# A change to a kernel

A Trainium2 kernel in raw Bass. Each change is traced through the code before it is run; then its result is given, and at the end why.

## The inputs

From the reference program:

~~~python
D_MODEL = 1024
BATCH = 1
SEQ = 256
DEPTH = 2
MLA_HEADS = 8
MLA_NOPE = 64
MLA_ROPE = 32
MLA_QK = MLA_NOPE + MLA_ROPE
MLA_V = 64
Q_LORA = 384
KV_LORA = 256
ROPE_THETA = 10000.0
Q_BLOCK = 128
MLA_WIDTH = MLA_HEADS * MLA_V
HG_HEADS = 4
HG_DK = 128
HG_DV = 128
HG_CHUNK = 32
HG_KW = HG_HEADS * HG_DK
HG_WIDTH = HG_HEADS * HG_DV
D_FF = -(-8 * D_MODEL // (3 * 256)) * 256
NORM_EPS = 1e-6
IN_SPLITS = (Q_LORA, KV_LORA, MLA_ROPE, HG_KW, HG_KW, HG_WIDTH, HG_WIDTH, D_MODEL, D_MODEL)
D_IN = sum(IN_SPLITS)
HEAD_DIM = 64
N_ATTN_HEADS = 8
N_KV_HEADS = 2
GQA_GROUP = N_ATTN_HEADS // N_KV_HEADS
ATTN_WIDTH = N_ATTN_HEADS * HEAD_DIM
KV_WIDTH = N_KV_HEADS * HEAD_DIM
ROPE_DIM = HEAD_DIM // 4
ROPE_THETA_2 = 500000.0
DILATED_PATTERNS = ((128, 1), (512, 4), (2048, 16))
ATTN_BLOCK = 128
SSM_HEAD_DIM = 64
SSM_HEADS = 16
SSM_INNER = SSM_HEADS * SSM_HEAD_DIM
SSM_GROUPS = 2
D_STATE = 128
CONV_WIDTH = 4
CHUNK = 128
CONV_CH = SSM_INNER + 2 * SSM_GROUPS * D_STATE
def setup_inputs(seed=0):
    out = dict(first_inputs(seed))
    for name, value in second_inputs(seed + 1).items():
        if name != "x":
            out[name + "_2"] = value
    return out
def setup_inputs(seed=0):
    import zlib
    import numpy as np
    out = dict(_drawn_inputs(seed))
    spreads = {}
    factors = {'mla_norm_cq': 8.0,
     'mla_norm_ckv': 8.0,
     'mla_q_norm': 8.0,
     'mla_k_norm': 8.0,
     'hg_out_norm': 3.833,
     'conv_b_2': 5.426,
     'ssm_norm_2': 14.013,
     'norm_ffn_2': 3.865,
     'final_norm_2': 8.146}
    for name, (base, spread) in spreads.items():
        noise = np.random.default_rng([zlib.crc32(name.encode()), seed]).standard_normal(out[name].shape)
        drawn = base * np.exp(spread * noise) if base else spread * noise
        out[name] = __import__('jax').numpy.asarray(drawn.astype(out[name].dtype))
    for name, factor in factors.items():
        out[name] = (out[name] * factor).astype(out[name].dtype)
    return out
~~~

## The kernel

This version passes the check below. Parts that the changes do not touch are left out, as marked.

~~~python
import math
from contextlib import ExitStack
import numpy as np
import concourse.bass as bass
from concourse import mybir
F32 = mybir.dt.float32
F32R = mybir.dt.float32r
I32 = mybir.dt.int32
U8 = mybir.dt.uint8
ALU = mybir.AluOpType
ACT = mybir.ActivationFunctionType
AX = mybir.AxisListType
P = 128
T = 256
NT = T // P
D = 1024
KD = D // P
DEPTH = 2
FF = 2816
FW = 256
FSTEPS = FF // FW
RING = 6
SLOT = 1024
QL, KVL, RA = 384, 256, 32
HA, NOPE, DQK, DV = 8, 64, 96, 64
# ... lines 26 to 28 left out
HB, HKV, DB = 8, 2, 64
RB = 16
SH, SP, SI, SN = 16, 64, 1024, 128
# ... lines 32 to 40 left out
M_X, M_CQ, M_CKV, M_QK, M_HG, M_Y, M_H, RS = 0, 2, 4, 8, 40, 48, 50, 64
# ... lines 42 to 45 left out
        self.k, self.layer = 0, None
    def begin(self, layer):
        self.layer = layer
    def mark(self, name=None):
        self.k += 1
        if name is not None:
            self.table[self.layer, name] = self.k
        return self.sem, 1
    def slot(self, what, g):
        self.k += 1
        self.table[what, g] = self.k
        return self.sem, 1
    def of(self, what, g):
        return self.sem, (self.old[what, g] if self.old else 1)
    def at(self, layer, name):
        return self.sem, (self.old[layer, name] if self.old else 1)
    def now(self, layer):
        return self.sem, self.k
class Chunk:
    def __init__(self, name, weight, rows, col, ncols, nk, ktiles, stat, tile0, wide=False):
        self.name, self.weight, self.rows, self.col, self.ncols = name, weight, rows, col, ncols
        self.ktiles, self.stat, self.tile0, self.wide = ktiles, stat, tile0, wide
# ... lines 68 to 88 left out
    turned = whole("hf")
# ... lines 90 to 95 left out
    spare = whole("gate1") + whole("gate2") + whole("gate3")
# ... lines 97 to 117 left out
def plan_b():
    ch = {}
    def add(*args, **kw):
# ... lines 121 to 144 left out
        self.slot_no, self.turn, self.before, self.pair, self.pair_turn = {}, {}, {}, {}, {}
# ... lines 146 to 204 left out
OPERANDS = (
# ... lines 206 to 217 left out
LOOK = RING - 1
LAYERS = [(block, l) for block in range(2) for l in range(DEPTH)]
BASE, SLOTS = {}, []
for _layer in LAYERS:
    BASE[_layer] = len(SLOTS)
# ... lines 223 to 226 left out
for _g, (_layer, _s) in enumerate(SLOTS):
    LANDED[_g % RING] += 32 if ORD[_layer[0]].is_gate_up(_s) else 16
    LANDINGS.append(LANDED[_g % RING])
def build(nc, A, out, table):
    ctx = ExitStack()
    with ctx:
        def sb(name, shape, dt=F32):
            return ctx.enter_context(nc.sbuf_tensor(name, shape, dt))
# ... lines 235 to 242 stand in the diff
        w_hi = sb("w_hi", [P, RING, SLOT], F32R)
        w_lo = sb("w_lo", [P, RING, SLOT], F32R)
        gains = sb("gains", [P, D])
        gcol = sb("gcol", [P, 2, KD])
        gqk = sb("gqk", [P, 2])
        const = sb("const", [P, C_END])
        masks = sb("masks", [P, 6, 32], U8)
# ... lines 250 to 252 left out
        small = sb("small", [P, 208])
        halves = sb("halves", [P, 2])
        epsilons = sb("epsilons", [P, 32])
        ssm = sb("ssm", [P, 352])
        rows = sb("rows", [P, P])
        conv = sb("conv", [P, 60])
        arena = sb("arena", [P, 26112])
# ... lines 260 to 266 stand in the diff
        def carve(at, *shape):
            v = arena[:, at:at + int(np.prod(shape))]
            names = "abcd"[:len(shape)]
            if len(shape) == 1:
                return v
            return v.rearrange(f"p ({' '.join(names)}) -> p {' '.join(names)}",
                               **{c: s for c, s in zip(names[1:], shape[1:])})
        hrow = carve(0, NT, D)
        xdump = carve(2048, NT, D)
# ... lines 276 to 281 stand in the diff
        zq = carve(6144, NT, 512)
        zf = carve(7168, NT, 512)
        vh = carve(8192, NT, 512)
        sg = carve(9216, NT, 512)
        QK = carve(10240, NT, 16, DQK)
        hQ, hK, hP, hR = (carve(18432 + 1024 * i, 1024) for i in range(4))
        AT = carve(22528, HG, 3, P)
# ... lines 289 to 320 left out
        PE, AC, DV_, PO = (Progress(nc, ctx, n, table) for n in
                           ("tensor_steps", "scalar_steps", "vector_steps", "gpsimd_steps"))
        by = {"act": AC, "dve": DV_}
        x_in = [sem(f"x_half{half}_loaded") for half in range(2)]
# ... lines 325 to 328 left out
        landed = [sem(f"weights_landed{r}") for r in range(RING)]
# ... lines 330 to 350 left out
        def bc(ap, shape):
            return ap.to_broadcast(shape)
# ... lines 353 to 360 left out
        def _(sp):
            def x_half(half):
                cols = slice(half * 512, half * 512 + 512)
# ... lines 364 to 396 left out
            def ffn_load(layer, s, kind, i, q):
# ... lines 398 to 402 left out
                if kind == "gu":
                    dst = place.rearrange("p (k u n) -> p k u n", k=2, u=2)
# ... lines 405 to 449 left out
        def _(pe):
# ... lines 451 to 485 left out
                        st, tile = (stat["st"], k) if k < 4 else (stat["h"], k - 4)
# ... lines 487 to 613 left out
            def shared_a(layer, name, kind, i):
# ... lines 615 to 629 left out
                elif kind == "G":
# ... lines 631 to 635 left out
                    for n in range(HG * NT // 2 if i < 2 else HG * NT):
                        tile = n * P
                        for r in range(4 if i < 6 else 2):
                            own = slice(tile + 32 * r, tile + 32 * r + 32)
                            out_ = b[32 * r:32 * r + 32, n * 32:n * 32 + 32]
                            if i < 2:
                                own = slice(own.start + i * 512, own.stop + i * 512)
                                mm = pe.matmul(b[32 * r:32 * r + 32, n * 64:n * 64 + 64], hK[:, own],
                                               twice[:, :, own], start=True, stop=True)
                            elif i < 6:
                                mm = pe.matmul(out_, keys[:, own], queries[:, own], start=True, stop=True)
                            elif i == 6:
                                left, right = (slice(tile + 64 * r + 32 * u, tile + 64 * r + 32 * u + 32) for u in range(2))
                                mm = pe.matmul(b[64 * r:64 * r + 32, n * 32:n * 32 + 32], keys[:, left],
                                               queries[:, right], start=True, stop=True)
                            else:
                                mm = pe.matmul(b[32 * r:32 * r + 32, n * 64:n * 64 + 64], keys[:, own],
                                               queries[:, tile + 64:tile + P], start=True, stop=True)
                    mm.then_inc(*PE.mark(name))
                elif name == "GX":
                    pe.wait_ge(*DV_.at(layer, "X8"))
                    b = bank_of(layer, name)
                    for hd in range(HG):
                        mm = pe.matmul(b[:, hd * P:(hd + 1) * P], X[:, 0, hd * T:hd * T + P],
                                       X[:, 0, hd * T + P:hd * T + T], start=True, stop=True)
                    mm.then_inc(*PE.mark(name))
                elif kind == "oH":
# ... lines 663 to 666 left out
                    for hd in range(HG):
                        cols = slice(hd * P, (hd + 1) * P)
                        if i == 0:
                            mm = pe.matmul(b[:, cols], AT[:, hd, 0, :], vh[:, 0, cols], start=True, stop=True)
                        else:
                            pe.matmul(b[:, cols], AT[:, hd, 2, :], vh[:, 0, cols], start=True, stop=False)
                            mm = pe.matmul(b[:, cols], AT[:, hd, 1, :], vh[:, 1, cols], start=False, stop=True)
# ... lines 674 to 685 left out
            def shared_b(layer, name, kind, i):
# ... lines 687 to 694 left out
                elif kind == "xT":
                    pe.wait_ge(*AC.at(layer, f"xb{i // 2}.t1"))
                    transposes(layer, name, [xd[:, t, k * P:(k + 1) * P] for k in (2 * i, 2 * i + 1)
                                             for t in range(NT)])
                elif kind == "xsT":
                    pe.wait_ge(*AC.at(layer, f"conv_silu{i % 2}"))
                    t, half = i // 2, i % 2
# ... lines 702 to 708 left out
                elif name == "cs":
# ... lines 710 to 714 left out
                    for t in range(NT):
                        for r0 in (0, 32):
                            mm = pe.matmul(b[r0:r0 + 32, 64 + t * P:64 + (t + 1) * P], ssm[:, 144 + 16 * t:176 + 16 * t],
                                           tri, start=True, stop=True)
                    mm.then_inc(*PE.mark(name))
                elif kind == "cr":
# ... lines 721 to 724 left out
                    banks = [bank_of(layer, f"cr{i + k}") for k in range(2)]
                    for k in range(2):
                        for u in range(2):
                            hd = 2 * (i + k) + u
                            mm = pe.matmul(banks[k][:, u * T:(u + 1) * T], bc(head_row[:, hd:hd + 1], [P, P]),
                                           csT[:, :], start=True, stop=True)
                        mm.then_inc(*PE.mark(f"cr{i + k}"))
                elif kind == "y":
# ... lines 733 to 736 left out
                    for u in range(2):
                        hd = 2 * i + u
                        E = Ex[PAIRS.index(i) % 3][:, u, :]
                        cols = slice(hd * SP, (hd + 1) * SP)
# ... lines 741 to 743 left out
                        mm = pe.matmul(b[:, at:at + SP], E[:, 2 * P:3 * P], xs[:, 1, cols], start=False, stop=True)
                    mm.then_inc(*PE.mark(name))
                elif kind == "ssT":
                    pe.wait_ge(*DV_.at(layer, f"ys{i // 2}"))
                    transposes(layer, name, [ys[:, t, k * P:(k + 1) * P] for k in (2 * i, 2 * i + 1)
                                             for t in range(NT)])
                else:
                    raise ValueError(name)
# ... lines 752 to 792 stand in the diff
                    r = g % RING
                    pe.wait_ge(*AC.of("hi", g))
                    if first_use:
                        pe.wait_ge(*AC.at(layer, f"fT{i}"))
                    for dst, tile, t, first, last, cols in cells:
                        high(dst, stat["st"], tile, t, w_hi[:, r, cols], first)
                    pe.wait_ge(*DV_.of("lo", g))
                    for dst, tile, t, first, last, cols in cells:
                        cross(dst, stat["st"], tile, t, w_lo[:, r, cols])
                    if first_use:
                        pe.wait_ge(*DV_.at(layer, f"fT{i}"))
# ... lines 804 to 813 stand in the diff
                        down_sweep(g, 10, down_cells(g, 10, (0,), (t,)), t == 0)
                        down_sweep(g + 1, 10, down_cells(g + 1, 10, (0,), (t,))).then_inc(*PE.mark(f"x_half{t}"))
                        mm = down_sweep(g, 10, down_cells(g, 10, (1,), (t,)))
                        if t:
                            mm.then_inc(*PE.slot("used", g))
                        mm = down_sweep(g + 1, 10, down_cells(g + 1, 10, (1,), (t,)))
                        mm.then_inc(*(PE.slot("used", g + 1) if t else PE.mark("x_row0")))
                def last_down(g):
                    down_sweep(g, 10, down_cells(g, 10, (0,)), True)
                    down_sweep(g + 1, 10, down_cells(g + 1, 10, (0,))).then_inc(*PE.mark("x_half"))
                    down_sweep(g, 10, down_cells(g, 10, (1,))).then_inc(*PE.slot("used", g))
                    down_sweep(g + 1, 10, down_cells(g + 1, 10, (1,), (0,))).then_inc(*PE.mark("x_tile"))
                    if layer != LAYERS[-1]:
                        after = LAYERS[LAYERS.index(layer) + 1]
                        PE.begin(after)
                        shared(after, "nT0")
                        shared(after, "nT1")
# ... lines 831 to 850 stand in the diff
                    last_down(g + 6)
            for layer in LAYERS:
                PE.begin(layer)
                for item in ORD[layer[0]].plan:
                    if item[0] == "slot":
                        run_slot(layer, item[1], item[2])
# ... lines 857 to 862 left out
        def _(act):
            split = [0]
            def split_until(layer, n):
                n = min(BASE[layer] + n, TOTAL)
                for g in range(split[0], n):
                    act.wait_ge(*landed_at(g))
                    if g >= RING:
                        act.wait_ge(*PE.of("used", g - RING))
                    w = words(g)
                    act.activation(w_hi[:, g % RING, 0:w], w_raw[:, g % RING, 0:w], ACT.Copy)\
                        .then_inc(*AC.slot("hi", g))
                split[0] = max(split[0], n)
# ... lines 875 to 878 left out
            def wait_product(layer, name):
                o = ORD[layer[0]]
                end = o.chunk_end(name)
                split_until(layer, end + LOOK)
                act.wait_ge(*PE.of("used", BASE[layer] + end - 1))
                pair = o.pair[name]
                return acc[2 * pair], acc[2 * pair + 1]
# ... lines 886 to 893 stand in the diff
                    split_until(layer, max(i, 1))
                    act.wait_ge(*PE.at(layer, name))
                    b = misc[ORD[layer[0]].turn[name] % 4]
                elif kind == "nT" and (i < 2 or layer[0] == 1):
                    split_until(layer, 3)
                    act.wait_ge(*PE.at(layer, name))
                    b = misc[ORD[layer[0]].turn[name] % 4]
                else:
                    b = wait_bank(layer, name)
                for k in range(2):
                    act.activation(h_hi[:, 2 * i + k, :], b[:, k * T:(k + 1) * T], ACT.Copy,
                                   scale=gcol[:, kind == "mT", 2 * i + k:2 * i + k + 1])\
                        .then_inc(*AC.mark(f"hi.{name}"))
            def inv(layer, kind, t):
                c = {"x": RS + M_X, "x/2": RS + M_H, "y": RS + M_Y}[kind] + t
                return small[:, c:c + 1]
# ... lines 910 to 914 left out
            def softmax(layer, g):
# ... lines 916 to 920 left out
                for i in range(n):
# ... lines 922 to 924 left out
                    scale = small[:, r:r + 1] if block == 0 else float(DB) ** -0.5
# ... lines 926 to 928 left out
            def turned_weights(layer, g):
                b = wait_bank(layer, f"PT{g}")
                if g >= 2:
                    act.wait_ge(*PE.at(layer, f"O{g - 2 if layer[0] == 0 else (g - 2) // 2 * 2}"))
                act.activation(PTx[layer[0]][:, g % 2, :], b[:, :], ACT.Copy).then_inc(*AC.mark(f"PT{g}"))
            def weighed(layer, g):
                tile, step, n, t = weighed_cells(layer[0], g)
                b = wait_bank(layer, f"O{g}")
                act.activation(st_hi[:, tile:tile + step * (n - 1) + 1:step, t * P:(t + 1) * P],
# ... lines 938 to 967 stand in the diff
                banks = wait_product(layer, name)
                n = ORD[layer[0]].chunks[name].ncols
                for t in range(NT):
                    scale = 1.0 if rms is None else inv(layer, rms, t)
                    act.activation(dst(t), banks[t][:, 0:n], func, scale=scale).then_inc(*AC.mark(f"{name}.t{t}"))
            def body_a(layer):
# ... lines 974 to 986 left out
                act.wait_ge(*PO.at(layer, "r.nT"))
                for i in range(2):
                    copy_product(layer, f"mla{i}", lambda t: zm[:, t, 336 * i:336 * i + 336], rms="x")
                act.wait_ge(*AC.now(layer))
                for t in range(NT):
                    act.activation(sq[:, 0, 0:4, :].rearrange("p a b -> p (a b)"), zm[:, t, 0:QL], ACT.Square, scale=QL ** -0.5,
                                   accum_out=small[:, M_CQ + t:M_CQ + t + 1]).then_inc(*AC.mark())
# ... lines 994 to 996 left out
                    act.wait_ge(*AC.now(layer))
# ... lines 998 to 1004 left out
                for i in range(2):
                    banks = wait_product(layer, f"ukv{i}")
# ... lines 1007 to 1012 left out
                for t in range(NT):
                    src = zm[:, t, QL + KVL:].rearrange("p (a d) -> p a d", a=1)
                    act.activation(QK[:, t, 8:16, NOPE:DQK], bc(src, [P, 8, RA]), ACT.Copy).then_inc(*AC.mark("kpe"))
                act.wait_ge(*AC.now(layer))
# ... lines 1017 to 1020 left out
                for i in range(2):
                    b = wait_bank(layer, f"hqT{i}")
                    act.activation(hQ[:, 512 * i:512 * i + 512], b[:, :], ACT.Copy).then_inc(*AC.mark(f"hqT{i}"))
# ... lines 1024 to 1029 left out
                banks = wait_product(layer, "hg")
# ... lines 1031 to 1076 left out
            def body_b(layer):
# ... lines 1078 to 1085 left out
                banks = wait_product(layer, "q")
# ... lines 1087 to 1095 left out
                def channels(i):
# ... lines 1097 to 1101 left out
                    for k in (2 * i, 2 * i + 1):
                        act.activation(cv[:, k, :], b[:, (k % 2) * T:(k % 2 + 1) * T], ACT.Identity,
                                       scale=conv[:, 36 + k:37 + k], bias=conv[:, 48 + k:49 + k])\
# ... lines 1105 to 1115 left out
                def group_squares(g):
                    act.wait_ge(*DV_.at(layer, f"ysz{g}"))
                    for t in range(NT):
                        c = M_HG + 2 * g + t
                        act.activation(zs[:, t, 512 * g:512 * g + 512], ys[:, t, 512 * g:512 * g + 512], ACT.Square,
                                       scale=(SI // 2) ** -0.5,
                                       accum_out=small[:, c:c + 1]).then_inc(*AC.mark(f"ms.s{g}"))
                def decays(hp):
# ... lines 1124 to 1128 left out
                    E = Ex[j % 3]
# ... lines 1130 to 1176 left out
                for t in range(NT):
                    act.activation(zs[:, t, 0:512], acc[2 * ORD[1].pair["z0"] + t][:, :], ACT.Silu,
                                   scale=inv(layer, "x", t)).then_inc(*AC.mark(f"z0.t{t}"))
# ... lines 1180 to 1207 left out
            act.activation(early[:, :], halves[:, 0:1], ACT.Copy).then_inc(loaded_table, 1)
# ... lines 1209 to 1216 left out
            def final_square(t, half):
                v = slice(half * 512, half * 512 + 512)
                c = 2 * t + half
                act.wait_ge(*DV_.at(LAYERS[-1], f"x_ffn{2 * half + t}"))
                act.activation(xdump[:, t, v], x[:, t, v], ACT.Square, scale=D ** -0.5,
                               accum_out=small[:, c:c + 1]).then_inc(fin_ms, 1)
# ... lines 1223 to 1234 left out
        def _(dve):
            split = [0]
            def split_until(layer, n):
                n = min(BASE[layer] + n, TOTAL)
                for g in range(split[0], n):
                    dve.wait_ge(*AC.of("hi", g))
                    w = words(g)
                    dve.tensor_tensor(w_lo[:, g % RING, 0:w], w_raw[:, g % RING, 0:w],
                                      w_hi[:, g % RING, 0:w].bitcast(F32), ALU.subtract)\
                        .then_inc(*DV_.slot("lo", g))
                split[0] = max(split[0], n)
# ... lines 1246 to 1249 left out
            def wait_product(layer, name):
                o = ORD[layer[0]]
                end = o.chunk_end(name)
                split_until(layer, end + LOOK)
                dve.wait_ge(*PE.of("used", BASE[layer] + end - 1))
                pair = o.pair[name]
                return acc if o.chunks[name].wide else acc[2 * pair:2 * pair + 2]
            def operand(layer, name):
                where, tile, n, scale = OPERANDS[layer[0]][name]
# ... lines 1259 to 1267 stand in the diff
                    split_until(layer, max(i, 1))
                else:
                    split_until(layer, 3 if kind == "nT" else ORD[layer[0]].before["misc", name] + LOOK)
                b = misc[ORD[layer[0]].turn[name] % 4]
                dve.wait_ge(*AC.at(layer, f"hi.{name}"))
                for k in range(2):
                    dve.scalar_tensor_tensor(out=h_lo[:, 2 * i + k, :], in0=b[:, k * T:(k + 1) * T],
                                             scalar=gcol[:, kind == "mT", 2 * i + k:2 * i + k + 1],
                                             in1=h_hi[:, 2 * i + k, :].bitcast(F32), op0=ALU.mult,
                                             op1=ALU.subtract).then_inc(*DV_.mark(name))
            def row_max(layer, g):
# ... lines 1279 to 1289 left out
                dve.wait_ge(*DV_.now(layer))
                dve.tensor_reduce(small[:, 128 + c:128 + c + n], v, AX.X, ALU.max).then_inc(*DV_.mark())
                dve.wait_ge(*DV_.now(layer))
# ... lines 1293 to 1300 left out
            def normal_weights(layer, g):
# ... lines 1302 to 1304 left out
                dve.reciprocal(small[:, 176 + c:176 + c + n], small[:, 160 + c:160 + c + n]).then_inc(*DV_.mark())
                dve.wait_ge(*DV_.now(layer))
                v = Sx[block][g % 4].rearrange("p (h k) -> p h k", h=n)
                r = small[:, 176 + c:176 + c + n].rearrange("p (h a) -> p h a", a=1)
                dve.tensor_tensor(v, v, bc(r, [P, n, keys]), ALU.mult).then_inc(*DV_.mark(f"pn{g}"))
            def weighed(layer, g):
                tile, step, n, t = weighed_cells(layer[0], g)
                dve.wait_ge(*AC.at(layer, f"hi.O{g}"))
                b = misc[ORD[layer[0]].turn[f"O{g}"] % 4]
                hi, lo = (v[:, tile:tile + step * (n - 1) + 1:step, t * P:(t + 1) * P] for v in stat["st"])
                dve.tensor_tensor(lo, b[:, 0:n * P].rearrange("p (k q) -> p k q", k=n), hi.bitcast(F32),
                                  ALU.subtract).then_inc(*DV_.mark(f"O{g}"))
            def rotate(layer, x1, x2, cos, sin, scratch, name):
                a, b_, c, d = scratch
                for dst, u, v in ((a, x1, cos), (b_, x2, sin), (c, x1, sin), (d, x2, cos)):
                    dve.tensor_tensor(dst, u, v, ALU.mult).then_inc(*DV_.mark())
                dve.wait_ge(*DV_.now(layer))
                dve.tensor_tensor(x1, a, b_, ALU.subtract).then_inc(*DV_.mark())
                dve.tensor_tensor(x2, c, d, ALU.add).then_inc(*DV_.mark(name))
            def residual(layer, banks, names):
# ... lines 1325 to 1330 stand in the diff
                r = small[:, RS + t:RS + t + 1]
                dve.scalar_tensor_tensor(out=r, in0=small[:, 2 * t:2 * t + 1], scalar=EPS_B,
                                         in1=small[:, 2 * t + 1:2 * t + 2], op0=ALU.add, op1=ALU.add)\
                    .then_inc(fin_sum, 1)
            def link(ins):
                ins.then_inc(chain, 1)
# ... lines 1337 to 1351 left out
            def rope_angles():
# ... lines 1353 to 1360 left out
                for dst, quarter in ((angs, 0.0), (wrap, 0.25)):
# ... lines 1362 to 1365 left out
                    for part in tau_parts:
                        link(dve.scalar_tensor_tensor(out=dst, in0=turns_, scalar=-part, in1=dst, op0=ALU.mult,
                                                      op1=ALU.add))
                    if quarter:
                        link(dve.tensor_scalar(dst, dst, math.pi / 2, None, ALU.add))
                    last = dve.tensor_scalar(dst, dst, 3.1415925, -3.1415925, ALU.min, ALU.max)
                    if quarter:
                        last.then_inc(angles_in, 1)
                    else:
# ... lines 1375 to 1430 stand in the diff
                    DV_.begin(layer)
            def level(layer, i):
                h = 1 << (i - 1)
                Q, K, D1, R, Y = (v.rearrange("p (b u h) -> p b u h", u=2, h=h)
                                  for v in (hQ, hK, hP, hR, X[:, i % 2, :]))
                if i == 1:
# ... lines 1437 to 1439 left out
                dve.wait_ge(*PO.at(layer, f"D{i - 1}"))
# ... lines 1441 to 1444 left out
            def body_a(layer):
                l = layer[1]
                dve.wait_ge(*norms_at(layer))
                for i in range(0 if layer == LAYERS[0] else 2, 4):
                    norm_operand(layer, f"nT{i}")
                    if layer == LAYERS[0] and i == 1:
                        dve.wait_ge(lb_T, 2)
                        dve.tensor_copy(gcol[:, 1, :], acc[3][:, 8:16]).then_inc(gcol_0, 1)
# ... lines 1453 to 1455 left out
                        dve.tensor_tensor(lbw[:, 4:8], lbw[:, 4:8], lbw[:, 8:12], ALU.subtract).then_inc(shifted, 1)
                split_until(layer, ORD[0].chunk_end("mla1") + LOOK)
                dve.wait_ge(*par_at(layer))
                dve.wait_ge(*PO.at(layer, "r.c"))
# ... lines 1460 to 1478 left out
                for hd in range(HG):
                    cols = slice(hd * T, (hd + 1) * T)
                    lb, om = lbs[:, l, hd:hd + 1], lbc[:, l, hd:hd + 1]
                    dve.tensor_scalar(hP[:, cols], hP[:, cols], om, lb, ALU.mult, ALU.add).then_inc(*DV_.mark())
                    dve.tensor_scalar(hK[:, cols], hK[:, cols], om, None, ALU.mult).then_inc(*DV_.mark())
# ... lines 1484 to 1513 left out
                for i in range(8):
# ... lines 1515 to 1529 left out
                    cells = near.rearrange("p h t q -> p (h t) q")
# ... lines 1531 to 1533 left out
                    if i < 2:
                        half = cells[:, 4 * i:4 * i + 4, :]
# ... lines 1536 to 1596 left out
            def body_b(layer):
# ... lines 1598 to 1705 left out
                def weighted_decays(hp):
                    E = Ex[PAIRS.index(hp) % 3]
# ... lines 1708 to 1843 left out
    rows, low = np.arange(P)[:, None], np.float32(-1e30)
    scale_b = float(DB) ** -0.5
    for tile, at, keys in ((0, 0, P), (1, P, T)):
# ... lines 1847 to 1852 left out
    inv = (1.0 / (np.float32(10000.0) ** (np.arange(0, RA, 2, dtype=np.float32) / RA))).astype(np.float32)
# ... lines 1854 to 1897 left out
~~~

## The check

Each version is built for the chip and then run in the instruction-level simulator with its race detector on. The run must end, and the outputs must be finite and agree with the reference within bounds. A version can fail by a data race, a semaphore race, a deadlock, NaN or inf, wrong values, a read of memory that it has not written, or a refusal by the build. The simulator fills memory that was never written with NaN and refuses most reads of bytes that still belong to an earlier tile.

## Change 1, to the kernel above

~~~diff
--- before.py
+++ after.py
@@ -235,8 +235,8 @@
         def sem(name):
             return ctx.enter_context(nc.semaphore(name))
         x = sb("x", [P, NT, D])
-        h_hi = sb("h_hi", [P, KD, T], F32R)
-        h_lo = sb("h_lo", [P, KD, T], F32R)
+        h_both = sb("h_both", [P, KD, 2, T], F32R)
+        h_hi, h_lo = h_both[:, :, 0, :], h_both[:, :, 1, :]
         st_hi = sb("st_hi", [P, 5, T], F32R)
         st_lo = sb("st_lo", [P, 5, T], F32R)
         w_raw = sb("w_raw", [P, RING, SLOT])
@@ -260,7 +260,8 @@
         csT = sb("csT", [P, T], F32R)
         head_row = sb("head_row", [P, SH], F32R)
         acc = [ctx.enter_context(nc.psum_tensor(f"acc{i}", [P, 512], F32)) for i in range(4)]
-        misc = [ctx.enter_context(nc.psum_tensor(f"misc{i}", [P, 512], F32)) for i in range(4)]
+        misc_all = ctx.enter_context(nc.psum_tensor("misc", [P, 4, 512], F32))
+        misc = [misc_all[:, i, :] for i in range(4)]
         ident = const[:, C_ID:C_ID + P]
         tri = const[:, C_TRI:C_TRI + P]
         stat = {"h": (h_hi, h_lo), "st": (st_hi, st_lo)}
@@ -276,6 +277,10 @@
         warm = carve(8192, P)
         f_silu = carve(4096, NT, FW)
         f_act = carve(4608, NT, FW)
+        f_low = (carve(5120, 2, T), carve(5632, 2, T))
+        f_gate = carve(6144, 2, T)
+        f_up = carve(6656, 2, T)
+        r_row = carve(7168, T)
         gate = carve(0, NT, 2048)
         zm = carve(4096, NT, 672)
         X = carve(4096, 2, 1024)
@@ -752,41 +757,61 @@
             def feed_forward(layer):
                 o = ORD[layer[0]]
                 base = BASE[layer] + o.ffn0
-                def gate_up(g, i, behind, between=None):
-                    pe.wait_ge(*DV_.at(layer, behind))
-                    banks = acc[2 * o.pair["wo0"]:2 * o.pair["wo0"] + 2] if i == 0 else misc[2:4]
+                def gate_up(g):
+                    pe.wait_ge(*DV_.at(layer, "wo0.t1"))
+                    banks = acc[2 * o.pair["wo0"]:2 * o.pair["wo0"] + 2]
                     for q in range(4):
-                        if between is not None and q == 2:
-                            turn(between)
-                        if i == 0 and q == 1:
+                        if q == 1:
                             shared(layer, "mT2")
                             shared(layer, "mT3")
                         cells = [(banks[t][:, :], 2 * q + kk, t, q == 0 and kk == 0, q == 3 and kk == 1,
                                   slice(kk * 512, kk * 512 + 512)) for kk in range(2) for t in range(NT)]
                         r = (g + q) % RING
                         pe.wait_ge(*AC.of("hi", g + q))
-                        if i == 0:
-                            pe.wait_ge(*AC.at(layer, f"hi.mT{q}"))
+                        pe.wait_ge(*AC.at(layer, f"hi.mT{q}"))
                         for dst, tile, t, first, last, cols in cells:
                             high(dst, stat["h"], tile, t, w_hi[:, r, cols], first)
                         pe.wait_ge(*DV_.of("lo", g + q))
                         for dst, tile, t, first, last, cols in cells:
                             cross(dst, stat["h"], tile, t, w_lo[:, r, cols])
-                        if i == 0:
-                            pe.wait_ge(*DV_.at(layer, f"mT{q}"))
+                        pe.wait_ge(*DV_.at(layer, f"mT{q}"))
                         for dst, tile, t, first, last, cols in cells:
                             mm = low(dst, stat["h"], tile, t, w_hi[:, r, cols], last)
                         mm.then_inc(*PE.slot("used", g + q))
-                def turn(i):
-                    pe.wait_ge(*DV_.at(layer, f"f{i}"))
+                def gate_up_turned(g, behind, between=None):
+                    pe.wait_ge(*DV_.at(layer, behind))
+                    for q in range(4):
+                        if between is not None and q == 2:
+                            between()
+                        cells = [(misc[n], 2 * q + kk, slice(kk * 512 + n * P, kk * 512 + n * P + P))
+                                 for kk in range(2) for n in range(4)]
+                        r = (g + q) % RING
+                        pe.wait_ge(*AC.of("hi", g + q))
+                        for bank, tile, cols in cells:
+                            pe.matmul(bank[:, :], w_hi[:, r, cols], h_both[:, tile, :, :].rearrange("p u t -> p (u t)"),
+                                      start=tile == 0, stop=False)
+                        pe.wait_ge(*DV_.of("lo", g + q))
+                        for bank, tile, cols in cells:
+                            mm = pe.matmul(bank[:, T:2 * T], w_lo[:, r, cols], h_hi[:, tile, :], start=False,
+                                           stop=tile == KD - 1)
+                        mm.then_inc(*PE.slot("used", g + q))
+                def turn_first():
+                    spare = acc[2 * o.pair["wo1"]:2 * o.pair["wo1"] + 2]
+                    pe.wait_ge(*DV_.at(layer, "wo1.t1"))
+                    pe.wait_ge(*PO.at(layer, "r.mT"))
+                    for t in range(NT):
+                        c = RS + M_Y + t
+                        tr = pe.transpose(spare[1][:, t * P:(t + 1) * P], bc(small[:, c:c + 1], [P, P]), ident)
+                    tr.then_inc(*PE.mark("r_row"))
+                    pe.wait_ge(*DV_.at(layer, "f0"))
                     for kk in range(2):
                         for t in range(NT):
                             at = kk * T + t * P
-                            tr = pe.transpose(misc[0][:, at:at + P], f_act[:, t, kk * P:(kk + 1) * P], ident)
-                    tr.then_inc(*PE.mark(f"fT{i}"))
+                            tr = pe.transpose(spare[0][:, at:at + P], f_act[:, t, kk * P:(kk + 1) * P], ident)
+                    tr.then_inc(*PE.mark("fT0"))
                 def down_cells(g, i, halves, tiles=range(NT)):
                     q = (g - base) % 2
-                    return [(acc[2 * half + t][:, :], q + (2 if i == 10 else 0), t, i == 0 and q == 0,
+                    return [(acc[2 * half + t][:, :], q + 2 * (i % 2), t, i == 0 and q == 0,
                              i == 10 and q == 1, slice(half * 512, half * 512 + 512))
                             for half in halves for t in tiles]
                 def down_sweep(g, i, cells, first_use=False):
@@ -804,10 +829,8 @@
                     for dst, tile, t, first, last, cols in cells:
                         mm = low(dst, stat["st"], tile, t, w_hi[:, r, cols], last)
                     return mm
-                def down(g, i, between=None):
+                def down(g, i):
                     for q in range(2):
-                        if between is not None and q == 1:
-                            turn(between)
                         down_sweep(g + q, i, down_cells(g + q, i, range(2)), q == 0).then_inc(*PE.slot("used", g + q))
                 def last_rows(g):
                     for t in range(NT):
@@ -831,20 +854,17 @@
                         PE.begin(layer)
                     down_sweep(g + 1, 10, down_cells(g + 1, 10, (1,), (1,))).then_inc(*PE.slot("used", g + 1))
                 g = base
-                gate_up(g, 0, behind="wo0.t1")
-                gate_up(g + 4, 1, behind="mT3", between=0)
-                pe.wait_ge(*DV_.at(layer, "wo1.t1"))
+                gate_up(g)
+                gate_up_turned(g + 4, "mT3", between=turn_first)
                 pe.wait_ge(*DV_.at(layer, "f0"))
+                pe.wait_ge(*DV_.at(layer, "r_row"))
                 down(g + 8, 0)
-                turn(1)
                 g += 10
-                for i in range(2, FSTEPS - 1):
-                    gate_up(g, i, behind=f"f{i - 1}")
+                for i in range(2, FSTEPS):
+                    gate_up_turned(g, f"up{i - 1}")
                     down(g + 4, i - 1)
-                    turn(i)
                     g += 6
-                gate_up(g, FSTEPS - 1, behind=f"f{FSTEPS - 2}")
-                down(g + 4, FSTEPS - 2, between=FSTEPS - 1)
+                g -= 6
                 if layer == LAYERS[-1]:
                     last_rows(g + 6)
                 else:
@@ -886,8 +906,8 @@
             def operand(layer, name):
                 where, tile, n, scale = OPERANDS[layer[0]][name]
                 b = wait_bank(layer, name)
-                dst = stat[where][0][:, tile:tile + n, :].rearrange("p k t -> p (k t)")
-                act.activation(dst, b[:, 0:n * T], ACT.Copy, scale=scale).then_inc(*AC.mark(f"hi.{name}"))
+                act.activation(stat[where][0][:, tile:tile + n, :], b[:, 0:n * T].rearrange("p (k t) -> p k t", k=n),
+                               ACT.Copy, scale=scale).then_inc(*AC.mark(f"hi.{name}"))
             def norm_operand(layer, name):
                 kind, i = name[:2], int(name[2])
                 if layer == LAYERS[0] and kind == "nT":
@@ -938,30 +958,36 @@
                                b[:, 0:n * P].rearrange("p (k q) -> p k q", k=n), ACT.Copy).then_inc(*AC.mark(f"hi.O{g}"))
             def feed_forward(layer):
                 o = ORD[layer[0]]
-                def silu(s_end, i, used_s):
-                    split_until(layer, s_end + LOOK)
-                    act.wait_ge(*PE.of("used", BASE[layer] + used_s))
-                    if i == 0:
-                        act.wait_ge(*PO.at(layer, "r.mT"))
+                def silu_first(s):
+                    split_until(layer, s + 3 + LOOK)
+                    act.wait_ge(*PE.of("used", BASE[layer] + s + 3))
+                    act.wait_ge(*PO.at(layer, "r.mT"))
                     for t in range(NT):
-                        b = acc[2 * o.pair["wo0"] + t] if i == 0 else misc[2 + t]
-                        act.activation(f_silu[:, t, :], b[:, 0:FW], ACT.Silu, scale=inv(layer, "y", t))\
-                            .then_inc(*AC.mark(f"f{i}.t{t}"))
-                def turned(s_end, i):
-                    split_until(layer, s_end + LOOK)
-                    act.wait_ge(*PE.at(layer, f"fT{i}"))
-                    at = 2 if i == FSTEPS - 1 else 0
-                    act.activation(st_hi[:, at:at + 2, :].rearrange("p k t -> p (k t)"), misc[0][:, :], ACT.Copy)\
-                        .then_inc(*AC.mark(f"fT{i}"))
+                        act.activation(f_silu[:, t, :], acc[2 * o.pair["wo0"] + t][:, 0:FW], ACT.Silu,
+                                       scale=inv(layer, "y", t)).then_inc(*AC.mark(f"f0.t{t}"))
+                    split_until(layer, s + 4 + LOOK)
+                    act.wait_ge(*PE.at(layer, "fT0"))
+                    act.activation(st_hi[:, 0:2, :].rearrange("p k t -> p (k t)"), acc[2 * o.pair["wo1"]][:, :],
+                                   ACT.Copy).then_inc(*AC.mark("fT0"))
+                def silu_turned(s, i):
+                    split_until(layer, s + 4 + LOOK)
+                    act.wait_ge(*PE.of("used", BASE[layer] + s + 3))
+                    for u in range(2):
+                        act.activation(f_low[u], misc_all[:, 2 * u:2 * u + 2, T:2 * T], ACT.Copy)\
+                            .then_inc(*AC.mark(f"low{i}.{u}"))
+                    if i < FSTEPS - 1:
+                        split_until(layer, s + 5 + LOOK)
+                    act.wait_ge(*DV_.at(layer, f"gate{i}"))
+                    act.activation(f_silu, f_gate, ACT.Silu).then_inc(*AC.mark(f"f{i}"))
+                    act.wait_ge(*DV_.at(layer, f"f{i}"))
+                    at = 2 * (i % 2)
+                    act.activation(st_hi[:, at:at + 2, :], f_act, ACT.Copy).then_inc(*AC.mark(f"fT{i}"))
                 s = o.ffn0
-                silu(s + 3, 0, s + 3)
-                turned(s + 4, 0)
-                silu(s + 8, 1, s + 7)
-                turned(s + 10, 1)
+                silu_first(s)
+                silu_turned(s + 4, 1)
                 s += 10
                 for i in range(2, FSTEPS):
-                    silu(s + 4, i, s + 3)
-                    turned(s + 6, i)
+                    silu_turned(s, i)
                     s += 6
                 split[0] = max(split[0], BASE[layer] + o.slots)
             def copy_product(layer, name, dst, func=ACT.Copy, rms=None):
@@ -1259,9 +1285,10 @@
                 split_until(layer, ORD[layer[0]].before["misc", name] + LOOK)
                 dve.wait_ge(*AC.at(layer, f"hi.{name}"))
                 b = misc[ORD[layer[0]].turn[name] % 4]
-                hi, lo = (s[:, tile:tile + n, :].rearrange("p k t -> p (k t)") for s in stat[where])
-                dve.scalar_tensor_tensor(out=lo, in0=b[:, 0:n * T], scalar=scale, in1=hi.bitcast(F32),
-                                         op0=ALU.mult, op1=ALU.subtract).then_inc(*DV_.mark(name))
+                hi, lo = (s[:, tile:tile + n, :] for s in stat[where])
+                dve.scalar_tensor_tensor(out=lo, in0=b[:, 0:n * T].rearrange("p (k t) -> p k t", k=n), scalar=scale,
+                                         in1=hi.bitcast(F32), op0=ALU.mult, op1=ALU.subtract)\
+                    .then_inc(*DV_.mark(name))
             def norm_operand(layer, name):
                 kind, i = name[:2], int(name[2])
                 if layer == LAYERS[0] and kind == "nT":
@@ -1325,6 +1352,12 @@
                 for (half, t, b), name in zip(banks, names):
                     v = x[:, t, half * 512:half * 512 + 512]
                     dve.tensor_tensor(v, v, b[:, :], ALU.add).then_inc(*DV_.mark(name))
+            def scaled_residual(layer, banks, names):
+                for (half, t, b), name in zip(banks, names):
+                    v = x[:, t, half * 512:half * 512 + 512]
+                    c = RS + M_Y + t
+                    dve.scalar_tensor_tensor(out=v, in0=b[:, :], scalar=small[:, c:c + 1], in1=v, op0=ALU.mult,
+                                             op1=ALU.add).then_inc(*DV_.mark(name))
             n = [3]
             def row_sum(t):
                 dve.wait_ge(fin_ms, 2 * t + 2)
@@ -1375,56 +1408,67 @@
                         link(last)
             def feed_forward(layer):
                 o = ORD[layer[0]]
-                def gated(s_end, i):
-                    split_until(layer, s_end + LOOK)
+                def gated_first(s):
+                    split_until(layer, s + 3 + LOOK)
                     for t in range(NT):
-                        dve.wait_ge(*AC.at(layer, f"f{i}.t{t}"))
-                        b = acc[2 * o.pair["wo0"] + t] if i == 0 else misc[2 + t]
-                        c = RS + M_Y + t
-                        dve.scalar_tensor_tensor(out=f_act[:, t, :], in0=b[:, FW:2 * FW], scalar=small[:, c:c + 1],
-                                                 in1=f_silu[:, t, :], op0=ALU.mult, op1=ALU.mult)\
-                            .then_inc(*DV_.mark(f"f{i}"))
-                def turned(s_end, i):
-                    split_until(layer, s_end + LOOK)
+                        dve.wait_ge(*AC.at(layer, f"f0.t{t}"))
+                        dve.tensor_tensor(f_act[:, t, :], acc[2 * o.pair["wo0"] + t][:, FW:2 * FW], f_silu[:, t, :],
+                                          ALU.mult).then_inc(*DV_.mark("f0"))
+                    split_until(layer, s + 4 + LOOK)
+                    dve.wait_ge(*PE.at(layer, "r_row"))
+                    dve.tensor_copy(r_row, acc[2 * o.pair["wo1"] + 1][:, 0:T]).then_inc(*DV_.mark("r_row"))
+                    dve.wait_ge(*AC.at(layer, "fT0"))
+                    hi, lo = (v[:, 0:2, :].rearrange("p k t -> p (k t)") for v in stat["st"])
+                    dve.tensor_tensor(lo, acc[2 * o.pair["wo1"]][:, :], hi.bitcast(F32), ALU.subtract)\
+                        .then_inc(*DV_.mark("fT0"))
+                def gated_turned(s, i):
+                    split_until(layer, s + 4 + LOOK)
+                    dve.wait_ge(*AC.at(layer, f"low{i}.0"))
+                    dve.tensor_tensor(f_gate, misc_all[:, 0:2, 0:T], f_low[0], ALU.add).then_inc(*DV_.mark())
+                    dve.wait_ge(*AC.at(layer, f"low{i}.1"))
+                    dve.tensor_tensor(f_up, misc_all[:, 2:4, 0:T], f_low[1], ALU.add).then_inc(*DV_.mark(f"up{i}"))
+                    dve.wait_ge(*DV_.now(layer))
+                    dve.tensor_tensor(f_gate, f_gate, bc(r_row.rearrange("p (a t) -> p a t", a=1), [P, 2, T]),
+                                      ALU.mult).then_inc(*DV_.mark(f"gate{i}"))
+                    if i < FSTEPS - 1:
+                        split_until(layer, s + 5 + LOOK)
+                    dve.wait_ge(*AC.at(layer, f"f{i}"))
+                    dve.tensor_tensor(f_act, f_up, f_silu, ALU.mult).then_inc(*DV_.mark(f"f{i}"))
                     dve.wait_ge(*AC.at(layer, f"fT{i}"))
-                    at = 2 if i == FSTEPS - 1 else 0
-                    hi, lo = (s[:, at:at + 2, :].rearrange("p k t -> p (k t)") for s in stat["st"])
-                    dve.tensor_tensor(lo, misc[0][:, :], hi.bitcast(F32), ALU.subtract)\
-                        .then_inc(*DV_.mark(f"fT{i}"))
+                    at = 2 * (i % 2)
+                    hi, lo = (v[:, at:at + 2, :] for v in stat["st"])
+                    dve.tensor_tensor(lo, f_act, hi.bitcast(F32), ALU.subtract).then_inc(*DV_.mark(f"fT{i}"))
                 s = o.ffn0
-                gated(s + 3, 0)
-                turned(s + 4, 0)
-                gated(s + 8, 1)
-                turned(s + 10, 1)
+                gated_first(s)
+                gated_turned(s + 4, 1)
                 s += 10
                 for i in range(2, FSTEPS):
-                    gated(s + 4, i)
-                    turned(s + 6, i)
+                    gated_turned(s, i)
                     s += 6
                     if layer == LAYERS[0] and i == 5:
                         rope_angles()
                 if layer == LAYERS[-1]:
                     dve.wait_ge(*PE.at(layer, "x_half0"))
-                    residual(layer, [(0, 0, acc[0])], ["x_ffn0"])
+                    scaled_residual(layer, [(0, 0, acc[0])], ["x_ffn0"])
                     dve.wait_ge(*PE.at(layer, "x_row0"))
-                    residual(layer, [(1, 0, acc[2])], ["x_ffn2"])
+                    scaled_residual(layer, [(1, 0, acc[2])], ["x_ffn2"])
                     dve.wait_ge(*PE.at(layer, "x_half1"))
-                    residual(layer, [(0, 1, acc[1])], ["x_ffn1"])
+                    scaled_residual(layer, [(0, 1, acc[1])], ["x_ffn1"])
                     row_sum(0)
                     dve.wait_ge(*PE.of("used", BASE[layer] + o.slots - 1))
-                    residual(layer, [(1, 1, acc[3])], ["x_ffn3"])
+                    scaled_residual(layer, [(1, 1, acc[3])], ["x_ffn3"])
                     return
                 dve.wait_ge(*PE.at(layer, "x_half"))
-                residual(layer, [(0, t, acc[t]) for t in range(NT)], ["x_ffn0", "x_ffn1"])
+                scaled_residual(layer, [(0, t, acc[t]) for t in range(NT)], ["x_ffn0", "x_ffn1"])
                 dve.wait_ge(*PE.at(layer, "x_tile"))
-                residual(layer, [(1, 0, acc[2])], ["x_ffn2"])
+                scaled_residual(layer, [(1, 0, acc[2])], ["x_ffn2"])
                 if layer != LAYERS[-1]:
                     after = LAYERS[LAYERS.index(layer) + 1]
                     DV_.begin(after)
                     norm_operand(after, "nT0")
                     DV_.begin(layer)
                 dve.wait_ge(*PE.of("used", BASE[layer] + o.slots - 1))
-                residual(layer, [(1, 1, acc[3])], ["x_ffn3"])
+                scaled_residual(layer, [(1, 1, acc[3])], ["x_ffn3"])
                 if layer != LAYERS[-1]:
                     DV_.begin(after)
                     norm_operand(after, "nT1")
~~~

### Trace

1. Hunks in order.
- `h_both` [P, KD, 2, T] replaces `h_hi`/`h_lo`; both become strided views of the same total size.
- `misc_all` [P, 4, 512] replaces four one-bank PSUM tensors; `misc` becomes views of it.
- New arena views run from 5120 to 7424: `f_low`, `f_gate`, `f_up`, `r_row`.
- PE: `gate_up` now serves i=0 only, `gate_up_turned` serves i≥1 into all four `misc` banks, and `turn_first` uses the `wo1` pair of `acc`. `down_cells` picks tiles by `i % 2`; the `turn` calls go.
- ACT: `operand` uses 3-D views, and `silu_first`/`silu_turned` are new.
- DVE: `operand` views, `scaled_residual`, `gated_first`/`gated_turned`, new marks `r_row`, `up{i}`, `gate{i}`.

2. Space. `acc` is four banks and `misc_all` is 4 × 512 × 4 = 8 KiB per partition, four banks, so PSUM is eight banks as before. `r_row` ends at 7424 of 26112 arena words. SBUF tensors do not grow.

3. Algebra. The old product was silu(r·gate)·(r·up). The new i=0 line multiplies `acc[...][:, FW:2 * FW]` by `f_silu` without r, and `f_up` carries no r. `scaled_residual` multiplies the down sum by `small[:, RS + M_Y + t]`, per token, before adding x. r commutes with the down matmul, since it scales rows. For i≥1 the layout has tokens along the free axis, and `f_gate` is multiplied by `r_row` broadcast over both feature tiles. `r_row` is a transposed broadcast of the r column, so every partition holds r by token. The values agree.

4. Turned matmuls. Stationary `w_hi[:, r, cols]` is 128 columns; moving `h_both[:, tile, :, :]` is 512 contiguous words; the output is one bank. Columns 0:T get w_hi·h_hi, and T:2T get w_hi·h_lo plus w_lo·h_hi. `start=tile == 0` clears each bank once and every later matmul adds. `stop=False` on the last write of columns 0:T has no effect on data: the Trainium skill's PSUM page reports that the last flag changes nothing observable. gate uses n=0,1 and up uses n=2,3, matching `kk * 512 + n * P`.

5. Could ACT and DVE meet in a bank? ACT `low{i}.0` reads banks 0,1 and DVE then reads 0,1 after waiting on it. Meanwhile ACT `low{i}.1` reads 2,3, which DVE enters only after that mark. Each DVE add has one PSUM and one SBUF input, as required. These accesses are disjoint or ordered.

6. Scratch reuse for i=2 against i=1. `f_low` is rewritten by ACT after it waited `gate1`, issued after `wait_ge(*DV_.now(layer))` covered `up1`. `f_gate` is rewritten by DVE after DVE waited AC `f1`. `f_act` is rewritten after AC `fT1`. `misc` is rewritten by PE after `up1`. The new RAW on `f_gate` has the `now` wait.

7. `st` tiles: i=0 uses 0,1; i=1 uses 2,3; i=2 uses 0,1; i=10 uses 0,1. ACT's `fT2` write follows slots "used" of gate_up_turned(2), which PE issues after down(0). The in-order matmuls close the reuse.

8. Ring progress, with ffn0 as 0. `silu_first` splits through slot 7, then through 8. `silu_turned(4, 1)` splits through 12 (needing used 6), waits used 7, then splits through 13. PE needs 8,9 for down(0) and 10–13 for i=2. For i=2, the split reaches 18 (needing used 12), then 19 after used 13. DVE follows the same counts, and ACT issues the second split before waiting on `gate{i}`. No cycle appears.

9. `turn_first` inputs. It waits `wo1.t1` before touching the spare pair, `r.mT` before reading r, and `f0` before reading `f_act`. The residual of `wo1` precedes mT2/mT3, already consumed, so the `wo1.t1` wait is met.

10. Does anything protect the spare pair when down(0) starts? `fT0` now lies in `acc[2 * o.pair["wo1"]]`, where formerly it lay in `misc[0]`, outside the down accumulators. DVE reads it in `dve.tensor_tensor(lo, acc[2 * o.pair["wo1"]][:, :], hi.bitcast(F32), ALU.subtract)`, marked `fT0`. `down_cells` targets `acc[2 * half + t]` for both halves and both tiles, all four banks, this one included.

11. Waits on PE before that write: DV `f0`, then DV `r_row`, then inside `down_sweep` AC `hi` of slot 8 and AC `fT0`. Then `high(..., first)` issues with first true for i=0, q=0. Only after `high`, DV `lo` and `cross` does `pe.wait_ge(*DV_.at(layer, f"fT{i}"))` occur. DVE's order is `f0`, lo through 8, `r_row`, wait AC `fT0`, then the `fT0` subtraction. So `r_row` is one mark short of that read, and AC `fT0` covers only ACT's read.

12. Could an earlier wait imply DV `fT0`? Between `turn_first` and down(0), PE waits on hi and lo of slots 6 and 7. DVE emits lo through 7 before `f0`. hi of 8 precedes AC `fT0` in ACT's stream. PE waits on no i=1 vector mark before down(0). Matmul time for two quarters probably lets DVE finish first, but that is timing, not order.

13. The consequence: PE's first matmul overwrites `fT0` with nothing ordering DVE's read of the same bank. The Trainium skill's PSUM page counts a TensorE write against a VectorE read of one bank and quadrant as a collision.

14. The other bank, `spare[1]`, is covered by the `r_row` wait, and the `wo0` pair by `f0` together with ACT's marks before it. At the layer's end the next nT0/nT1 write `misc` after PE's waits on DV `fT10`, past all `misc` reads.

15. Ranking: the one fault found is the unordered PE write in down(0) against the DVE read of `acc[2 * o.pair["wo1"]]`, first met in the first layer's feed-forward. It does not depend on data. Values might come out right by timing, but a detector of unordered accesses should report it. The forecast is a data race.

Verdict before the run: it fails with a data race (chance of passing: 9 in 100).

### Result

The version failed with a data race.

~~~text
PsumBankConflict: PSUM bank conflict (core 0): PE WRITE(acc2) and the earlier DVE READ(acc2) both use PSUM bank 2, partitions 0-31, and nothing orders them: the earlier instruction is DVE instruction #250 and engine PE is only synchronized with DVE instructions through #249.
Prior Instruction I-13495 : DVE TensorTensor wait:S[scalar_steps]>=200 out=[dt.float32r@st_lo_set:[[1280, 128], [1, 512]]] in=[dt.float32@acc2_set:[[512, 128], [1, 512]], dt.float32@st_hi_set:[[1280, 128], [1, 512]]] op=AluOpType.subtract  update:S[vector_steps]++1
Current Instruction I-2758 :  PE Matmult out=[dt.float32@acc2_set:[[512, 128], [1, 512]]] in=[dt.float32r@w_hi_set+4608:[[6144, 128], [1, 512]], dt.float32r@st_hi_set:[[1280, 128], [1, 128]]] start_tensor_calc=True stop_tensor_calc=False tile_size=(128, 128) tile_position=(0, 0) 
~~~

## Trying a fix

Step 10 names the bank and steps 11 to 13 the missing order. The message's `acc2` is `acc[2 * o.pair["wo1"]]`, DVE #250 is the `fT0` subtraction, and #249, the limit of PE's knowledge, is the `r_row` copy. The repair must make PE wait for `fT0` before `down(g + 8, 0)`.

~~~diff
--- before.py
+++ after.py
@@ -858,5 +858,5 @@
                 gate_up_turned(g + 4, "mT3", between=turn_first)
                 pe.wait_ge(*DV_.at(layer, "f0"))
-                pe.wait_ge(*DV_.at(layer, "r_row"))
+                pe.wait_ge(*DV_.at(layer, "fT0"))
                 down(g + 8, 0)
                 g += 10
~~~

DVE marks `fT0` after `r_row`, so the later count covers both spare banks before the first matmul of `down(g + 8, 0)`. It needs only `turn_first`, ACT's copy and splits through slot 8, which rest on slots PE has already used, so no cycle forms. The main risk is a fault hidden behind this one: arena words under left-out views, or the simulator's view of columns 0:T, whose last matmul has `stop=False`. Chance of passing: 80 in 100.

The patched version passed the check.

The pass confirms that the wait on DV `fT0` orders the sweep behind DVE's subtraction, and neither risk named in the forecast showed; the patched version was not run on a chip. The patch cures the fault and keeps the whole change. It gives up a possible overlap: in the layer of the message, the `high` cells on acc0 and acc1 now wait too, though only the third cell writes the bank at fault. No other printed place needs mending.

## Why change 1 failed

The check requires an order between two engines' accesses to one PSUM bank in the same partitions; its message names bank 2, partitions 0-31. Before the change the same late wait in `down_sweep` sufficed, because DVE's `fT0` read was of `misc[0]`, which `down` does not write; there the wait had only to protect the operand in `st_lo`.

The Trainium skill's PSUM page says overlapping TensorE writes and VectorE reads of one bank and quadrant raise an error and mostly spoil the read data, so a run on a chip would go wrong whenever the two overlap (not run).

The trace in hindsight. The forecast was right. Step 11 decided it: "`r_row` is one mark short of that read".

For the layer of the message, step 13 is false in "PE's first matmul overwrites `fT0`": `down_cells` lists half 0 first, so acc0 and acc1 precede acc2, the third cell. The message agrees, since the weight offset 4608 = 4 × 1024 + 512 is the second half of its slot.

Step 12's "probably lets DVE finish first" is a guess; no run shows timing. In step 9 the place of the `wo1` residual, and in step 14 which of the `misc` banks the next nT0/nT1 take, rest on left-out lines. The patched version keeps both arrangements, and the check raised nothing there.

To carry over. When an intermediate moves into a PSUM bank that a later matmul accumulates into, list every reader of the intermediate and check that the first write to that bank is ordered after every one of those reads, by a direct wait or by a chain of waits; a wait placed later in the sweep for another operand does not cover it.
